# A change to a kernel

A Trainium2 kernel in raw Bass for eight cores. Each change is traced through the code before it is run; then its result is given, and at the end why.

## The inputs

From the reference program:

~~~python
D_MODEL = 1024
BATCH = 1
SEQ = 512
DEPTH = 1
CHUNK = 64
Q_BLOCK = 128
DSA_WIDTH = D_MODEL // 2
DSA_HEAD_DIM = 64
DSA_HEADS = DSA_WIDTH // DSA_HEAD_DIM
IDX_HEADS = 8
IDX_DIM = 64
TOPK_MAX = 256
HG_WIDTH = D_MODEL - DSA_WIDTH
HG_DK = 128
HG_HEADS = HG_WIDTH // HG_DK
HG_DV = HG_WIDTH // HG_HEADS
D_FF = ((8 * D_MODEL // 3 + 255) // 256) * 256
ALPHA = (2.0 * DEPTH) ** 0.25
BETA = (8.0 * DEPTH) ** -0.25
LN_EPS = 1e-5
RMS_EPS = 1e-6
SPLIT_SIZES = (DSA_WIDTH, DSA_WIDTH, DSA_WIDTH, IDX_HEADS * IDX_DIM, IDX_DIM, IDX_HEADS,
               HG_HEADS * HG_DK, HG_HEADS * HG_DK, HG_WIDTH, HG_WIDTH)
D_PROJ = sum(SPLIT_SIZES)
kernel_name = "hybrid_dsa_hgrn2_deepnorm_block"
_drawn_inputs = setup_inputs
def setup_inputs(seed: int = 0) -> dict:
    key = jax.random.key(seed)
    keys = jax.random.split(key, 16)
    f32 = jnp.float32
    x = jax.random.normal(keys[0], (BATCH, SEQ, D_MODEL), f32)
    col_scale = []
    for j, s in enumerate(SPLIT_SIZES):
        col_scale.append(jnp.full((s,), BETA if j in (2, 8) else 1.0, f32))
    col_scale = jnp.concatenate(col_scale)
    w_in = jax.random.normal(keys[1], (DEPTH, D_MODEL, D_PROJ), f32) * (D_MODEL ** -0.5) * col_scale
    w_out = jax.random.normal(keys[2], (DEPTH, D_MODEL, D_MODEL), f32) * (D_MODEL ** -0.5) * BETA
    hg_lb_logits = 0.1 * jax.random.normal(keys[3], (DEPTH + 1, HG_HEADS * HG_DK), f32)
    hg_norm_g = 1.0 + 0.02 * jax.random.normal(keys[4], (DEPTH, HG_WIDTH), f32)
    ln1_g = 1.0 + 0.02 * jax.random.normal(keys[5], (DEPTH, D_MODEL), f32)
    ln1_b = 0.02 * jax.random.normal(keys[6], (DEPTH, D_MODEL), f32)
    w_gate = jax.random.normal(keys[7], (DEPTH, D_MODEL, D_FF), f32) * (D_MODEL ** -0.5) * BETA
    w_up = jax.random.normal(keys[8], (DEPTH, D_MODEL, D_FF), f32) * (D_MODEL ** -0.5) * BETA
    w_down = jax.random.normal(keys[9], (DEPTH, D_FF, D_MODEL), f32) * (D_FF ** -0.5) * BETA
    ln2_g = 1.0 + 0.02 * jax.random.normal(keys[10], (DEPTH, D_MODEL), f32)
    ln2_b = 0.02 * jax.random.normal(keys[11], (DEPTH, D_MODEL), f32)
    return {"x": x, "w_in": w_in, "w_out": w_out, "hg_lb_logits": hg_lb_logits,
            "hg_norm_g": hg_norm_g, "ln1_g": ln1_g, "ln1_b": ln1_b, "w_gate": w_gate,
            "w_up": w_up, "w_down": w_down, "ln2_g": ln2_g, "ln2_b": ln2_b}
def setup_inputs(seed=0):
    import zlib
    import numpy as np
    out = dict(_drawn_inputs(seed))
    spreads = {}
    factors = {'hg_lb_logits': 3.249,
     'hg_norm_g': 8.0,
     'ln1_g': 2.694,
     'ln1_b': 2.732,
     'ln2_g': 2.921,
     'ln2_b': 2.83}
    for name, (base, spread) in spreads.items():
        noise = np.random.default_rng([zlib.crc32(name.encode()), seed]).standard_normal(out[name].shape)
        drawn = base * np.exp(spread * noise) if base else spread * noise
        out[name] = __import__('jax').numpy.asarray(drawn.astype(out[name].dtype))
    for name, factor in factors.items():
        out[name] = (out[name] * factor).astype(out[name].dtype)
    return out
~~~

## The kernel

This version passes the check below. Parts that the changes do not touch are left out, as marked.

~~~python
from contextlib import ExitStack
import concourse.bass as bass
from concourse import mybir
F32 = mybir.dt.float32
F32R = mybir.dt.float32r
I32 = mybir.dt.int32
ALU = mybir.AluOpType
ACT = mybir.ActivationFunctionType
CORES = 8
P = 128
SEQ, D = 512, 1024
OWN = SEQ // CORES
PRIOR = SEQ - OWN
TILES = SEQ // P
KT = D // P
HEADS, DH = 8, 64
PAIRS = HEADS // 2
TOPK = 128
HG = 4
CH = 64
PRIOR_CHUNKS = PRIOR // CH
# ... lines 22 to 25 left out
IDX_SCALE = (64 ** -0.5) * (8 ** -0.5)
# ... lines 27 to 29 left out
LEVELS = [32, 16, 8, 4, 2, 1]
NL = len(LEVELS)
# ... lines 32 to 34 left out
OWN_COLUMNS = ((1536, 2120), (0, 3656))
OUT_TILES = [4, 5, 6, 7, 0, 1, 2, 3]
# ... lines 37 to 44 stand in the diff
         + [("value", 3144, 0), ("value", 3144, 1)]
         + [("in", "dv", 1280, 256)]
         + [("out", i) for i in range(KT // 2)]
         + [("ffn", c, i) for c in range(len(CHUNKS)) for i in range(KT // ffn_tiles(c))]
# ... lines 49 to 54 stand in the diff
OUT0 = SLABS.index(("out", 0))
DOWN0 = SLABS.index(("down", 0))
# ... lines 57 to 63 stand in the diff
    if SLABS[m][:3] == ("in", "dk", 768):
        FREED.append((RING, DECAYED))
    if SLABS[m][:3] == ("in", "dv", 1024):
# ... lines 67 to 69 left out
    if SLABS[m][:3] == ("in", "dv", 1280):
        FREED += [(RING + 4 + i, m) for i in range(4)]
PLACES = RING + 8
def slot_of(n):
    return FREED[n][0]
def loaded(n):
    return 16 * sum(1 for m in range(1, n + 1) if slot_of(m) == slot_of(n))
# ... lines 77 to 82 stand in the diff
X1T_BANK = (7, 4, 2, 3)
AT_BANK = [2 * (h // 4) + h % 2 for h in range(HEADS)]
# ... lines 85 to 113 left out
def array_of(n):
    def name(m):
        kind = SLABS[m][0]
        return "ik" if SLABS[m][1] == "ik" else "in" if kind in ("own", "value") else kind
    return name(n), sum(1 for m in range(n) if name(m) == name(n))
def build(nc, xT, x_own, absent, columns, ln1_g, ln1_b, ln2_g, ln2_b, slabs, out):
    with ExitStack() as ctx:
        def sem(name):
            return ctx.enter_context(nc.semaphore(name))
        top = [16512]
        def at(name, shape, dt, offset):
            return nc.alloc_sbuf_tensor_at(name, shape, dt, offset=offset)
# ... lines 126 to 134 left out
        ident = keep("ident", [P, P])
        level_mask = keep("level_mask", [P, NL, CH // 2], I32)
        dist = keep("dist", [P, SEQ])
        gone = keep("gone", [P, SEQ])
# ... lines 139 to 146 left out
        iw2 = keep("iw2", [P, PAIRS])
# ... lines 148 to 151 left out
        chunk_sum = keep("chunk_sum", [P, HG, PRIOR_CHUNKS])
# ... lines 153 to 159 left out
        xT_hi = keep("xT_hi", [P, KT, SEQ], F32R)
        xT_lo = keep("xT_lo", [P, KT, SEQ], F32R)
        raw_at = top[0]
        ring = keep("ring", [P, RING, 2048])
# ... lines 164 to 169 stand in the diff
        kkT = keep("kkT", [P, HG, SEQ])
        G_at = top[0]
        GT = keep("GT", [P, HG, SEQ])
        yT_at = top[0]
# ... lines 174 to 181 left out
        ik2_at = top[0]
        ik2 = keep("ik2", [P, SEQ])
        score_at = top[0]
        score = keep("score", [P, SEQ])
        hq_at = top[0]
        hqT = keep("hqT", [P, HG, OWN])
        kk_own = keep("kk_own", [P, HG, OWN])
        G_own = keep("G_own", [P, HG, OWN])
        qgT = keep("qgT", [P, HG, OWN])
        AT_at = top[0]
        AT = keep("AT", [P, TILES, HG, OWN])
        AT_lo = at("AT_lo", [P, TILES, HG * OWN], F32R, AT_at)
        AT_hi = at("AT_hi", [P, TILES, HG * OWN], F32R, ik2_at)
        o_rms = keep("o_rms", [P, 2])
        hgT = keep("hgT", [P, HG, OWN])
        aT = keep("aT", [P, PAIRS, OWN])
        x_raw = at("x_raw", [P, KT, SEQ], F32, kk_at)
        keep_state = at("keep_state", [P, SEQ], F32, bm_at)
# ... lines 200 to 205 stand in the diff
        ik_hi = at("ik_hi", [P, SEQ], F32R, bm_at + 4096)
        iq_parts = at("iq_parts", [P, PAIRS, 2, OWN], F32R, bm_at + 6144)
        iq_hi = at("iq_hi", [P, PAIRS, OWN], F32R, score_at)
        own_n = at("own_n", [P, 512], F32, bm_at + 2048)
        x1 = at("x1", [P, 512], F32, hq_at + 2048)
# ... lines 211 to 220 left out
        ps = ctx.enter_context(nc.psum_tensor("ps", [P, 8, 512], F32))
        x_loaded = [sem(f"x_loaded{i}") for i in range(len(FIRST))]
        slab_loaded = [sem(f"slab_loaded{s}") for s in range(PLACES)]
        first_loaded = [sem(f"first_loaded{i}") for i in range(len(FIRST))]
# ... lines 225 to 230 stand in the diff
        unit_done, unit_out = sem("unit_done"), sem("unit_out")
        own_copied, own_ps, own_out = sem("own_copied"), sem("own_ps"), sem("own_out")
        iw_ready, ik_ready = sem("iw_ready"), sem("ik_ready")
        ik_hi_done, ik_lo_done, iq_step = sem("ik_hi_done"), sem("ik_lo_done"), sem("iq_step")
        idx_done, rel_done, acc_done, acc_shifted = (sem(s) for s in ("idx_done", "rel_done", "acc_done", "acc_shifted"))
        topk_step, mask_ready, mask_spread, bias_ready = (
            sem(s) for s in ("topk_step", "mask_ready", "mask_spread", "bias_ready"))
        lb_step, lb_exp = sem("lb_step"), sem("lb_exp")
        f_done, kk_done, ln_done, G_done = sem("f_done"), sem("kk_done"), sem("ln_done"), sem("G_done")
        suffix, own_kept, R_done, R_exp, kd_mul = (sem(s) for s in ("suffix", "own_kept", "R_done", "R_exp", "kd_mul"))
        prior_ps, prior_out = sem("prior_ps"), sem("prior_out")
        lev_sub, lev_exp, lev_mul, lev_ps, A_step = (
            sem(s) for s in ("lev_sub", "lev_exp", "lev_mul", "lev_ps", "A_step"))
        qg_exp, qg_mul = sem("qg_exp"), sem("qg_mul")
        A_hi_done, A_lo_done = sem("A_hi_done"), sem("A_lo_done")
# ... lines 246 to 253 left out
        stats_done, stats_spread = sem("stats_done"), sem("stats_spread")
        x1T_ps, x1T_act, x1T_dve, x1_step = sem("x1T_ps"), sem("x1T_act"), sem("x1T_dve"), sem("x1_step")
        silu_done, h_done, h_ps, hT_out = (sem(s) for s in ("silu_done", "h_done", "h_ps", "hT_out"))
        last_step, stored = sem("last_step"), sem("stored")
        block = ctx.enter_context(nc.Block())
        def raw(n):
            s = slot_of(n)
            return ring[:, s, :] if s < RING else more[s - RING][:]
# ... lines 262 to 276 stand in the diff
        @block.sync
        def _(sp):
            def load(n):
                before = FREED[n][1]
                if before == DECAYED:
                    sp.wait_ge(kd_mul, 1)
                elif before == LOGITS:
                    sp.wait_ge(qk_done, 2)
                elif before == TURNED:
                    sp.wait_ge(pT_done, PAIRS)
                elif before is not None:
                    wait_used(sp, before)
# ... lines 289 to 300 stand in the diff
            sp.dma_start(gone[0:OWN, :], absent.partition_broadcast(OWN).rearrange("p a s -> p (a s)")
                         ).then_inc(gone_loaded, 16)
            for n in range(OWN_SLABS[KT // 2], own_rows[0]):
                load(n)
            sp.wait_ge(lev_ps, 1)
            sp.dma_start(x1[:], x_own).then_inc(res_loaded, 16)
            for n in range(own_rows[0], parameters[0]):
                load(n)
            sp.wait_ge(unit_done, OF_KIND["y"][3] + 1)
            for t, v in ((g1, ln1_g), (b1, ln1_b), (g2, ln2_g), (b2, ln2_b)):
                for half in range(2):
                    sp.dma_start(t[OWN * half:OWN * (half + 1), :],
                                 v[:, 512 * half:512 * (half + 1)].partition_broadcast(OWN).rearrange("p a d -> p (a d)")
                                 ).then_inc(par_loaded, 16)
            for n in range(parameters[0], NS):
                load(n)
            sp.wait_ge(last_step, 2)
            sp.dma_start(out[:, 0:256], x1[:, 0:256]).then_inc(stored, 16)
            sp.wait_ge(stored, 32)
        @block.tensor
        def _(pe):
            mm, turn = nc.tensor.matmul, nc.tensor.transpose
            def three(o, a_hi, a_lo, b_hi, b_lo, first, end):
                mm(o, a_hi, b_hi, start=first, stop=False)
                mm(o, a_hi, b_lo, start=False, stop=False)
                return mm(o, a_lo, b_hi, start=False, stop=end)
            def keep_warm(count):
                for _ in range(count):
# ... lines 329 to 343 stand in the diff
                if kind == "y":
                    pe.wait_ge(A_lo_done, 1)
                    for part in range(2):
                        for i in range(TILES):
                            c = slice(i * 512 + (2 * u + part) * P, i * 512 + (2 * u + part + 1) * P)
                            last = three(ps[:, j % 2, 256 * part:256 * part + 256], hi[:, c], lo[:, c],
# ... lines 350 to 358 stand in the diff
                        for kt in range(KT):
                            c = slice(kt * 256, kt * 256 + 256)
                            last = three(ps[:, j % 2, 256 * part:256 * part + 256], xT_hi[:, kt, i * P:(i + 1) * P],
                                         xT_lo[:, kt, i * P:(i + 1) * P], hi[:, c], lo[:, c], kt == 0, kt == KT - 1)
                else:
                    for kt in tiles:
                        c = slice((2 * kt + u) * P, (2 * kt + u + 1) * P)
                        last = three(ps[:, j % 2, :], hi[:, c], lo[:, c], xT_hi[:, kt, :], xT_lo[:, kt, :],
                                     kt == 0, kt == KT - 1)
                if KT - 1 in tiles:
# ... lines 369 to 389 stand in the diff
                    for half in range(2):
                        last = mm(ps[OWN * half:OWN * (half + 1), o_bank, 0:cols], stationary,
                                  raw(n)[:, (2 * kk + half) * cols:(2 * kk + half + 1) * cols],
                                  start=first and kk == 0, stop=end and kk == len(rows) - 1)
                last.then_inc(slab_used, 1)
            def own_products(p, parts=range(KT // 2)):
# ... lines 396 to 401 stand in the diff
            def own_turned(p):
                pe.wait_ge(own_copied, p + 1)
                if p:
                    pe.wait_ge(own_out, HQ + 1)
                for g in range(4):
                    last = turn(ps[:, 3, g * P:(g + 1) * P], own_n[:, g * P:(g + 1) * P], ident[:])
                last.then_inc(own_ps, 1)
            def four_heads(keys, h0, done):
                for h in range(h0, h0 + 4):
                    a, b = DH * (h % 2), OWN * AT_HALF[h]
                    last = mm(ps[b:b + OWN, 4 + AT_BANK[h], :], own_q[a:a + DH, h // 2, :], keys(a, h // 2),
# ... lines 413 to 433 left out
            def levels():
# ... lines 435 to 439 left out
                for l, m in enumerate(LEVELS):
                    bank, c = (6, 256 + 128 * l) if l < 2 else (7, 128 * (l - 2))
                    for h in range(HG):
                        X = E[:, l, h, :]
# ... lines 444 to 480 left out
            def weighted_values(g):
                pe.wait_ge(pT_out, 2 * (g // 2) + 2)
                bank = 4 if g < 2 else 7
                pe.wait_ge(masked, 1 if g < 2 else PAIRS)
                pe.wait_ge(unit_out, OF_KIND["dv"][1 if g < 2 else 3] + 1)
                for j in range(TILES):
                    for h in (2 * g, 2 * g + 1):
                        b, q = OWN * (h % 2), OWN * AT_HALF[h]
                        last = mm(ps[b:b + OWN, bank, (g % 2) * OWN:(g % 2 + 1) * OWN], vN[:, j, h * DH:(h + 1) * DH],
                                  pT[:, AT_BANK[h], j, q:q + OWN], start=(j == 0), stop=(j == TILES - 1))
                last.then_inc(pv_done, 1)
            def mix(i):
# ... lines 493 to 496 left out
                    pe.wait_ge(aT_out, i - 1)
                beside(MIX_BANK, OUT0 + i, 512, [(hgT if i < 2 else aT)[:, kt % 4, :] for kt in OUT_TILES[2 * i:2 * i + 2]],
# ... lines 499 to 516 stand in the diff
            unit(dk[3])
            unit(dv[0])
# ... lines 519 to 555 left out
            def turn_hidden(c):
# ... lines 557 to 559 left out
                for b in range(CHUNKS[c][1] // P):
                    last = turn(ps[:, 4 + c % 2, OWN * b:OWN * (b + 1)], h_n[OWN:P, c % 2, b * P:(b + 1) * P],
# ... lines 562 to 573 left out
        def _(act):
            def cp(o, i, scale=1.0):
                return nc.scalar.activation(o, i, ACT.Copy, scale=scale)
# ... lines 577 to 609 stand in the diff
                    c = 256 * (g // 2)
                    if g == 0:
                        act.wait_ge(mask_ready, 1)
                    cp(vN[:, 2 * u:2 * u + 2, c:c + 256], src.rearrange("p (i f) -> p i f", i=2)).then_inc(unit_out, 1)
                else:
                    cp(yT[:, 2 * g:2 * g + 2, :], src.rearrange("p (i f) -> p i f", i=2)).then_inc(unit_out, 1)
            def own_copy(p):
                wait_used(act, OWN_SLABS[(p + 1) * KT // 2 - 1])
# ... lines 618 to 622 left out
            def to_heads(p, scale):
# ... lines 624 to 626 left out
                cp(own_q[:], turned_of(p), scale).then_inc(own_out, 1)
            def exps(g):
                act.wait_ge(masked, g + 1)
                nc.scalar.activation(probs[:, g, :], probs[:, g, :], ACT.Exp, bias=nmax[:, g:g + 1], scale=-1.0,
                                     accum_out=rsum[:, g:g + 1]).then_inc(exp_done, 1)
# ... lines 632 to 653 stand in the diff
                    act.wait_ge(acc_done, g - 1)
# ... lines 655 to 667 stand in the diff
            nc.scalar.activation(qgT[:], G_own[:], ACT.Exp).then_inc(qg_exp, 1)
            own_copy(1)
            act.wait_ge(lev_sub, 2 * NL)
            nc.scalar.activation(E[:], E[:], ACT.Exp).then_inc(lev_exp, 1)
            out_of(dk[2])
# ... lines 673 to 682 stand in the diff
            cp(AT[0:OWN, 3, :, :].rearrange("p h t -> p (h t)"), ps[0:OWN, 5, 256:512]).then_inc(prior_out, 1)
            act.wait_ge(prior_out, 1)
# ... lines 685 to 698 stand in the diff
            turned_p(1)
            wait_used(act, VALUE0 + 1)
            for g in range(2):
                last = nc.scalar.activation(o_sq[:, g, :], ps[:, 6, g * P:(g + 1) * P], ACT.Square,
                                            accum_out=o_rms[:, g:g + 1])
            last.then_inc(sq_done, 1)
# ... lines 705 to 754 left out
            act.dma_start(out[:, 256:512], x1[:, 256:512]).then_inc(stored, 16)
        @block.vector
        def _(dve):
# ... lines 758 to 766 stand in the diff
                                ).then_inc(lo_done, 1)
            V.memset(eps_ln[:], LN_EPS)
            V.memset(eps_rms[:], RMS_EPS)
# ... lines 770 to 784 stand in the diff
            V.tensor_tensor(lb_e[:], lb_l, lb_m[:].unsqueeze(1).broadcast_to([P, 2, HG]), ALU.subtract).then_inc(lb_step, 1)
            dve.wait_ge(lb_exp, 1)
            V.tensor_tensor(lb_m[:], lb_e[:, 0, :], lb_e[:, 1, :], ALU.add).then_inc(lb_step, 1)
            dve.wait_ge(lb_step, 3)
            V.reciprocal(lb_m[:], lb_m[:]).then_inc(lb_step, 1)
            dve.wait_ge(lb_step, 4)
# ... lines 791 to 803 stand in the diff
            dve.wait_ge(iq_step, 1)
            for odd in range(2):
                rows = slice(OWN * odd, OWN * (odd + 1))
# ... lines 807 to 813 stand in the diff
                if g == 0:
                    ins = V.tensor_scalar(acc[:], rel[:, 0, :], iw2[:, 0:1], None, ALU.mult)
                else:
                    dve.wait_ge(acc_done, g)
                    ins = V.scalar_tensor_tensor(out=acc[:], in0=rel[:, g % 2, :], scalar=iw2[:, g:g + 1], in1=acc[:],
                                                 op0=ALU.mult, op1=ALU.add)
                ins.then_inc(acc_done, 1)
            dve.wait_ge(acc_shifted, 1)
            dve.wait_ge(consts_ready, 1)
            V.tensor_tensor(score[0:OWN, :], acc[0:OWN, :], half_sum[0:OWN, :], ALU.add).then_inc(topk_step, 1)
            dve.wait_ge(topk_step, 1)
            dve.wait_ge(gone_loaded, 16)
            V.scalar_tensor_tensor(out=score[0:OWN, :], in0=gone[0:OWN, :], scalar=NEG, in1=score[0:OWN, :],
# ... lines 827 to 832 stand in the diff
                    dve.wait_ge(topk_step, t + 2)
                    if t % 2 == 0:
                        V.max(out=top8[0:OWN, :], in_=score[0:OWN, :]).then_inc(topk_step, 1)
                    else:
# ... lines 837 to 889 stand in the diff
                V.tensor_tensor_reduce(out=probs[:, g, :], in0=ps[:, 4 + g, :], in1=probs[:, g, :], scale=-1.0,
                                       scalar=3.0e38, op0=ALU.add, op1=ALU.min, accum_out=nmax[:, g:g + 1]
                                       ).then_inc(masked, 1)
            for g in range(PAIRS):
                dve.wait_ge(exp_done, g + 1)
# ... lines 895 to 901 stand in the diff
                                ).then_inc(o_normed, 1)
            dve.wait_ge(o_turned, 1)
            dve.wait_ge(hg_scaled, HG)
            V.tensor_tensor(hgT[:].rearrange("p h t -> p (h t)"), ps[:, 6, 256:512],
                            hgT[:].rearrange("p h t -> p (h t)"), ALU.mult).then_inc(r_step, 1)
            def residual(s):
                wait_used(dve, (OUT0 + KT // 2, NS)[s] - 1)
# ... lines 909 to 953 left out
        def _(pool):
# ... lines 955 to 974 left out
            g.tensor_tensor(xo[:], xT_hi[:, :, PRIOR:SEQ].bitcast(F32), xT_lo[:, :, PRIOR:SEQ].bitcast(F32), ALU.add
                            ).then_inc(xo_ready, 1)
            then(g.iota(dist[:], pattern=[[-1, SEQ]], base=PRIOR, channel_multiplier=1,
                        allow_small_or_imprecise_dtypes=True))
            then(g.tensor_scalar(dist[OWN:P, :], dist[OWN:P, :], -float(OWN), None, ALU.add))
            then(g.tensor_scalar(score[:], dist[:], 0.0, None, ALU.max))
            then(g.tensor_scalar(dist[:], dist[:], -1.0, 0.0, ALU.mult, ALU.max))
# ... lines 982 to 988 stand in the diff
                g.tensor_scalar(kkT[:, h, :], GT[:, h, :], -1.0, 1.0, ALU.mult, ALU.add).then_inc(kk_done, 1)
            G4 = GT[:].rearrange("p h (c t) -> p h c t", t=CH)
            pool.wait_ge(suffix, PRIOR_CHUNKS)
            pool.wait_ge(own_kept, 2)
            for h in range(HG):
# ... lines 994 to 999 stand in the diff
                ref = G1[:, :, m - 1:m].broadcast_to([P, HG * CH // (2 * m), m])
                g.tensor_tensor(e1, ref, G1, ALU.subtract).then_inc(lev_sub, 1)
                g.tensor_tensor(e2, G2, ref, ALU.subtract).then_inc(lev_sub, 1)
            pool.wait_ge(R_exp, 1)
            g.tensor_tensor(kkT[:, :, 0:PRIOR], GT[:, :, 0:PRIOR], kkT[:, :, 0:PRIOR], ALU.mult).then_inc(kd_mul, 1)
# ... lines 1005 to 1039 left out
        own = tokens[OWN * c:OWN * (c + 1)]
# ... lines 1041 to 1051 left out
~~~

## The check

Each version is built for the chip and then run in the instruction-level simulator with its race detector on. The run must end, and the outputs must be finite and agree with the reference within bounds. A version can fail by a data race, a semaphore race, a deadlock, NaN or inf, wrong values, a read of memory that it has not written, or a refusal by the build. The simulator fills memory that was never written with NaN and refuses most reads of bytes that still belong to an earlier tile. The race detector takes semaphore waits and drains, with what follows from them, as order. Queue order serves between TensorE's matmuls and transposes, except in the row-tile case below; on another engine it does not order a compute instruction's write after an earlier compute instruction's read, whatever the distance. It also counts as data races, when nothing orders them, two engines on one PSUM bank and 32-partition quadrant, reads included; two matmuls from different row tiles of one tiling mode into one bank and quadrant; and two Pool instructions in which different Q7 cores both read or both write the same 16 partitions, the cores being counted from each operand's start partition. A wait on an engine's compute instruction covers its earlier compute instructions. Most reads of SBUF or PSUM bytes last written under another tensor's name are refused, padding included.

## Change 1, to the kernel above

~~~diff
--- before.py
+++ after.py
@@ -37,8 +37,8 @@
 FFN_TILES = [0, 1, 4, 5, 2, 3, 6, 7]
 def ffn_tiles(c):
     return 2 * 512 // CHUNKS[c][1]
-SLABS = ([("in", "hf", 2632, 256), ("in", "ik", 2048, 72)]
-         + [("own", 0, 0), ("own", 0, 1), ("in", "hf", 2888, 256), ("own", 0, 2), ("own", 0, 3)]
+SLABS = ([("value", 2632, 0), ("value", 2632, 1), ("in", "ik", 2048, 72)]
+         + [("own", 0, i) for i in range(KT // 2)]
          + [("in", "dk", 512, 256)]
          + [("own", 1, i) for i in range(KT // 2)]
          + [("in", "dk", 768, 256), ("in", "dv", 1024, 256), ("x", "y", 0, 256), ("x", "y", 1, 256)]
@@ -49,6 +49,7 @@
          + [("down", q) for q in range(FT // 2)])
 NS = len(SLABS)
 NDOWN = FT // 2
+HF_SLABS = [0, 1]
 SPLIT = [n for n, s in enumerate(SLABS) if s[0] in ("in", "x")]
 OWN_SLABS = [n for n, s in enumerate(SLABS) if s[0] == "own"]
 VALUE0 = SLABS.index(("value", 3144, 0))
@@ -57,7 +58,7 @@
 FFN_SLABS = [[n for n, s in enumerate(SLABS) if s[:2] == ("ffn", c)] for c in range(len(CHUNKS))]
 RING = 11
 DECAYED, LOGITS, TURNED = "decayed", "logits", "turned"
-USED = sorted(range(NS), key=lambda n: n + 2.5 * (n == SPLIT[2]))
+USED = list(range(NS))
 FREED = [(s, None) for s in range(RING)]
 for m in USED:
     FREED.append((FREED[m][0], m))
@@ -77,6 +78,7 @@
 UNITS = [(k, u, SLABS[n][1]) for k, n in enumerate(SPLIT) for u in range(2 if SLABS[n][3] == 256 else 1)]
 OF_KIND = {kind: [j for j, v in enumerate(UNITS) if v[2] == kind] for _, _, kind in UNITS}
 NU = len(UNITS)
+IK_BANK, IW_BANK = 4, 5
 MIX_BANK, DOWN_BANK = 5, 6
 FIRST = [(0, 1), (1, 2), (2, 4), (4, 6), (6, 8)]
 PIECE_OF = [i for i, (a, b) in enumerate(FIRST) for _ in range(a, b)]
@@ -164,6 +166,7 @@
         ring_lo = at("ring_lo", [P, RING, 2048], F32R, raw_at)
         w_hi_at = top[0]
         w_hi = keep("w_hi", [P, 2, 2048], F32R)
+        w_hi_flat = w_hi[:].rearrange("p k c -> p (k c)")
         xo_at = top[0]
         xo = keep("xo", [P, KT, OWN])
         kk_at = top[0]
@@ -200,6 +203,7 @@
         rel = at("rel", [P, 2, SEQ], F32, v_at)
         acc = at("acc", [P, SEQ], F32, v_at + 4096)
         half_sum = at("half_sum", [P, SEQ], F32, v_at + 6144)
+        ik_w = at("ik_w", [P, KT * P], F32R, yT_at)
         E = at("E", [P, NL, HG, OWN], F32, yT_at)
         pT = at("pT", [P, PAIRS, TILES, P], F32, kk_at)
         ik_lo = at("ik_lo", [P, SEQ], F32R, ik2_at)
@@ -225,6 +229,7 @@
         first_hi, first_lo = sem("first_hi"), sem("first_lo")
         small_loaded, gone_loaded, res_loaded, par_loaded = (
             sem(s) for s in ("small_loaded", "gone_loaded", "res_loaded", "par_loaded"))
+        hf_done, hf_out, iw_done = sem("hf_done"), sem("hf_out"), sem("iw_done")
         hi_done, lo_done, slab_used = sem("hi_done"), sem("lo_done"), sem("slab_used")
         const_step, ident_ready, consts_ready = sem("const_step"), sem("ident_ready"), sem("consts_ready")
         xT_hi_done, xT_lo_done, xo_ready = (sem(s) for s in ("xT_hi_done", "xT_lo_done", "xo_ready"))
@@ -262,15 +267,21 @@
         def wait_slab(eng, n):
             eng.wait_ge(slab_loaded[slot_of(n)], loaded(n))
         def wait_used(eng, n):
-            if n in SPLIT:
+            if n in HF_SLABS:
+                eng.wait_ge(hf_done, HG)
+            elif n == SPLIT[0]:
+                eng.wait_ge(iw_done, 1)
+            elif n in SPLIT:
                 eng.wait_ge(unit_done, sum(1 for k, _, _ in UNITS if SPLIT[k] <= n))
             else:
-                eng.wait_ge(slab_used, sum(1 for m in range(n + 1) if m not in SPLIT))
+                eng.wait_ge(slab_used, sum(1 for m in range(n + 1) if m not in SPLIT and m not in HF_SLABS))
         def ik_raw(n):
             return raw(n)[:, 0:KT * 72].rearrange("p (k c) -> p k c", c=72)[:, :, 0:DH]
         def ik_parts(w):
-            v = w[:, 0:KT * P].rearrange("p (k c) -> p k c", c=P)
+            v = w.rearrange("p (k c) -> p k c", c=P)
             return v[:, :, 0:DH], v[:, :, DH:P]
+        def unit_bank(j):
+            return IK_BANK if UNITS[j][2] == "ik" else j % 2
         def blocks(t, m):
             v = t.rearrange("p h (b t) -> p (h b) t", t=2 * m)
             return v[:, :, 0:m], v[:, :, m:2 * m]
@@ -289,12 +300,12 @@
                 name, row = array_of(n)
                 size = slabs[name].shape[2]
                 sp.dma_start(raw(n)[:, 0:size], slabs[name][row]).then_inc(slab_loaded[slot_of(n)], 16)
-            first = slabs[array_of(0)[0]][0]
+            name, row = array_of(0)
             for i, (a, b) in enumerate(FIRST):
-                sp.dma_start(raw(0)[:, 256 * a:256 * b], first[:, 256 * a:256 * b]).then_inc(first_loaded[i], 16)
+                c = slice(512 * (a % 4), 512 * (a % 4 + b - a))
+                sp.dma_start(raw(a // 4)[:, c], slabs[name][row + a // 4][:, c]).then_inc(first_loaded[i], 16)
                 sp.dma_start(x_raw[:, a:b, :], xT[:, a:b, :]).then_inc(x_loaded[i], 16)
             sp.dma_start(small_t[:], columns).then_inc(small_loaded, 16)
-            load(1)
             own_rows, parameters = ([n for n, f in enumerate(FREED[:NS]) if f[1] == e] for e in (LOGITS, VALUE0 + 1))
             for n in range(2, OWN_SLABS[KT // 2]):
                 load(n)
@@ -329,15 +340,10 @@
                     mm(ps[:, 1, 0:P], ident[:], ident[:], start=True, stop=True)
             def unit(j, tiles=range(KT)):
                 k, u, kind = UNITS[j]
-                n = SPLIT[k]
-                s = slot_of(n)
-                if kind == "ik":
-                    wait_slab(pe, n)
-                    pe.wait_ge(xo_ready, 1)
-                    for kt in range(KT):
-                        mm(ps[0:OWN, 4, 0:8], xo[:, kt, :], raw(n)[:, kt * 72 + DH:kt * 72 + 72],
-                           start=kt == 0, stop=kt == KT - 1)
-                pe.wait_ge(lo_done, k)
+                s = slot_of(SPLIT[k])
+                pe.wait_ge(lo_done, k + 1)
+                if kind == "dk":
+                    pe.wait_ge(hf_out, HG)
                 if j >= 2:
                     pe.wait_ge(unit_out, j - 1)
                 hi, lo = w_hi[:, k % 2, :], ring_lo[:, s, :]
@@ -350,9 +356,9 @@
                                          AT_hi[:, i, :], AT_lo[:, i, :], i == 0, i == TILES - 1)
                 elif kind == "ik":
                     for kt in range(KT):
-                        both = hi[:, kt * P:(kt + 1) * P]
-                        mm(ps[:, j % 2, :], both, xT_hi[:, kt, :], start=kt == 0, stop=False)
-                        last = mm(ps[:, j % 2, :], both, xT_lo[:, kt, :], start=False, stop=kt == KT - 1)
+                        both = ik_w[:, kt * P:(kt + 1) * P]
+                        mm(ps[:, IK_BANK, :], both, xT_hi[:, kt, :], start=kt == 0, stop=False)
+                        last = mm(ps[:, IK_BANK, :], both, xT_lo[:, kt, :], start=False, stop=kt == KT - 1)
                 elif kind == "dv":
                     for part in range(2):
                         i = 2 * u + part
@@ -369,21 +375,30 @@
                     last.then_inc(unit_done, 1)
             def first_units():
                 for kt in range(KT):
-                    for u in range(2):
-                        c = slice((2 * kt + u) * P, (2 * kt + u + 1) * P)
-                        if u == 0:
-                            pe.wait_ge(first_hi, PIECE_OF[kt] + 1)
-                            pe.wait_ge(xT_hi_done, kt + 1)
-                        mm(ps[:, u, :], w_hi[:, 0, c], xT_hi[:, kt, :], start=kt == 0, stop=False)
-                    for u in range(2):
-                        c = slice((2 * kt + u) * P, (2 * kt + u + 1) * P)
-                        if u == 0:
-                            pe.wait_ge(first_lo, PIECE_OF[kt] + 1)
-                            pe.wait_ge(xT_lo_done, kt + 1)
-                        mm(ps[:, u, :], ring_lo[:, 0, c], xT_hi[:, kt, :], start=False, stop=False)
-                        last = mm(ps[:, u, :], w_hi[:, 0, c], xT_lo[:, kt, :], start=False, stop=kt == KT - 1)
+                    c = [slice(512 * kt + P * h, 512 * kt + P * (h + 1)) for h in range(HG)]
+                    low = ring_lo[:, kt // 4, :]
+                    cl = [slice(512 * (kt % 4) + P * h, 512 * (kt % 4) + P * (h + 1)) for h in range(HG)]
+                    pe.wait_ge(first_hi, PIECE_OF[kt] + 1)
+                    pe.wait_ge(xT_hi_done, kt + 1)
+                    if kt < KT - 1:
+                        for h in range(HG):
+                            mm(ps[:, h, :], w_hi_flat[:, c[h]], xT_hi[:, kt, :], start=kt == 0, stop=False)
+                    pe.wait_ge(first_lo, PIECE_OF[kt] + 1)
+                    pe.wait_ge(xT_lo_done, kt + 1)
+                    for h in range(HG):
                         if kt == KT - 1:
-                            last.then_inc(unit_done, 1)
+                            mm(ps[:, h, :], w_hi_flat[:, c[h]], xT_hi[:, kt, :], start=False, stop=False)
+                        mm(ps[:, h, :], low[:, cl[h]], xT_hi[:, kt, :], start=False, stop=False)
+                        last = mm(ps[:, h, :], w_hi_flat[:, c[h]], xT_lo[:, kt, :], start=False, stop=kt == KT - 1)
+                        if kt == KT - 1:
+                            last.then_inc(hf_done, 1)
+            def index_weights():
+                wait_slab(pe, SPLIT[0])
+                pe.wait_ge(xo_ready, 1)
+                for kt in range(KT):
+                    last = mm(ps[0:OWN, IW_BANK, 0:8], xo[:, kt, :], raw(SPLIT[0])[:, kt * 72 + DH:kt * 72 + 72],
+                              start=kt == 0, stop=kt == KT - 1)
+                last.then_inc(iw_done, 1)
             def beside(o_bank, n, cols, rows, first, end):
                 wait_slab(pe, n)
                 for kk, stationary in enumerate(rows):
@@ -396,6 +411,8 @@
                 pe.wait_ge(xo_ready, 1)
                 if p:
                     pe.wait_ge(own_copied, p)
+                else:
+                    pe.wait_ge(hf_out, HG)
                 for i in parts:
                     beside(2, OWN_SLABS[p * KT // 2 + i], 512, [xo[:, kt, :] for kt in (2 * i, 2 * i + 1)],
                            i == 0, i == KT // 2 - 1)
@@ -499,18 +516,15 @@
                        i == 0, i == KT // 2 - 1)
             pe.wait_ge(ident_ready, 1)
             keep_warm(7)
-            hf, dk, dv, y = (OF_KIND[kind] for kind in ("hf", "dk", "dv", "y"))
+            dk, dv, y = (OF_KIND[kind] for kind in ("dk", "dv", "y"))
             first_units()
             unit(OF_KIND["ik"][0])
-            own_products(0, range(0, 3))
-            unit(hf[2], range(0, 4))
-            own_products(0, range(3, 4))
-            unit(hf[2], range(4, KT))
+            index_weights()
+            own_products(0)
+            unit(dk[0])
             own_turned(0)
-            unit(hf[3])
+            unit(dk[1])
             index()
-            unit(dk[0])
-            unit(dk[1])
             own_products(1)
             unit(dk[2])
             own_turned(1)
@@ -577,33 +591,33 @@
             def split_hi(k):
                 n = SPLIT[k]
                 wait_slab(act, n)
-                if k >= 2:
+                if k >= 3:
                     wait_used(act, SPLIT[k - 2])
+                elif k:
+                    act.wait_ge(hf_done, HG)
                 if SLABS[n][1] == "ik":
-                    ins = cp(ik_parts(w_hi[:, k % 2, :])[0], ik_raw(n))
+                    ins = cp(ik_parts(ik_w[:])[0], ik_raw(n))
                 else:
                     ins = cp(w_hi[:, k % 2, :], raw(n))
                 ins.then_inc(hi_done, 1)
             for i, (a, b) in enumerate(FIRST):
-                cols = slice(256 * a, 256 * b)
+                cols = slice(512 * (a % 4), 512 * (a % 4 + b - a))
                 act.wait_ge(first_loaded[i], 16)
-                cp(w_hi[:, 0, cols], raw(0)[:, cols]).then_inc(first_hi, 1)
+                cp(w_hi[:, a // 4, cols], raw(a // 4)[:, cols]).then_inc(first_hi, 1)
                 act.wait_ge(x_loaded[i], 16)
                 for kt in range(a, b):
                     cp(xT_hi[:, kt, :], x_raw[:, kt, :]).then_inc(xT_hi_done, 1)
-            split_hi(1)
+            split_hi(0)
             act.wait_ge(lb_step, 2)
             nc.scalar.activation(lb_e[:], lb_e[:], ACT.Exp).then_inc(lb_exp, 1)
             def out_of(j):
                 k, u, kind = UNITS[j]
                 act.wait_ge(unit_done, j + 1)
                 g = OF_KIND[kind].index(j)
-                src = ps[:, j % 2, :]
+                src = ps[:, unit_bank(j), :]
                 if kind == "ik":
-                    cp(ik2[0:OWN, :], ps[0:OWN, j % 2, :])
-                    cp(half_sum[0:OWN, :], ps[OWN:P, j % 2, :]).then_inc(unit_out, 1)
-                elif kind == "hf":
-                    nc.scalar.activation(kkT[:, g, :], src, ACT.Sigmoid).then_inc(unit_out, 1)
+                    cp(ik2[0:OWN, :], src[0:OWN, :])
+                    cp(half_sum[0:OWN, :], src[OWN:P, :]).then_inc(unit_out, 1)
                 elif kind == "dk":
                     cp(kT[:, g, :], src).then_inc(unit_out, 1)
                 elif kind == "dv":
@@ -632,22 +646,27 @@
             def turned_p(g):
                 act.wait_ge(pT_done, g + 1)
                 cp(pT[:, g, :, :].rearrange("p j q -> p (j q)"), ps[:, 2 + g % 2, :]).then_inc(pT_out, 1)
-            hf, dk, dv, y = (OF_KIND[kind] for kind in ("hf", "dk", "dv", "y"))
-            out_of(hf[0])
-            out_of(hf[1])
-            split_hi(2)
+            dk, dv, y = (OF_KIND[kind] for kind in ("dk", "dv", "y"))
+            for h in range(HG):
+                act.wait_ge(hf_done, h + 1)
+                nc.scalar.activation(kkT[:, h, :], ps[:, h, :], ACT.Sigmoid).then_inc(hf_out, 1)
             out_of(OF_KIND["ik"][0])
+            act.wait_ge(iw_done, 1)
             for half in range(2):
-                last = cp(iw2[OWN * half:OWN * (half + 1), :], ps[0:OWN, 4, half:8:2], IDX_SCALE)
+                last = cp(iw2[OWN * half:OWN * (half + 1), :], ps[0:OWN, IW_BANK, half:8:2], IDX_SCALE)
             last.then_inc(iw_ready, 1)
             act.wait_ge(ik_ready, 2)
             cp(ik_hi[:], ik2[:]).then_inc(ik_hi_done, 1)
+            split_hi(1)
+            for h in range(HG):
+                act.wait_ge(kk_done, h + 1)
+                nc.scalar.activation(GT[:, h, :], GT[:, h, :], ACT.Ln).then_inc(ln_done, 1)
             own_copy(0)
-            out_of(hf[2])
+            out_of(dk[0])
             to_heads(IQ, 1.0)
             cp(hqT[:], turned_of(HQ)).then_inc(own_out, 1)
-            split_hi(3)
-            out_of(hf[3])
+            split_hi(2)
+            out_of(dk[1])
             for g in range(PAIRS):
                 act.wait_ge(idx_done, g + 1)
                 if g >= 2:
@@ -655,13 +674,7 @@
                 nc.scalar.activation(rel[:, g % 2, :], ps[:, 4 + g, :], ACT.Relu).then_inc(rel_done, 1)
             act.wait_ge(acc_done, PAIRS)
             cp(half_sum[0:OWN, :], acc[OWN:P, :]).then_inc(acc_shifted, 1)
-            split_hi(4)
-            for h in range(HG):
-                act.wait_ge(kk_done, h + 1)
-                nc.scalar.activation(GT[:, h, :], GT[:, h, :], ACT.Ln).then_inc(ln_done, 1)
-            out_of(dk[0])
-            out_of(dk[1])
-            split_hi(5)
+            split_hi(3)
             act.wait_ge(R_done, HG)
             nc.scalar.activation(GT[:, :, 0:PRIOR], GT[:, :, 0:PRIOR], ACT.Exp).then_inc(R_exp, 1)
             act.wait_ge(own_kept, 2)
@@ -673,10 +686,8 @@
             to_heads(DQ, DH ** -0.5)
             nc.scalar.activation(hgT[:], turned_of(HGATE), ACT.Silu).then_inc(own_out, 1)
             out_of(dk[3])
-            split_hi(6)
+            split_hi(4)
             out_of(dv[0])
-            act.wait_ge(mask_ready, 2)
-            cp(gone[OWN:P, :], gone[0:OWN, :]).then_inc(mask_spread, 1)
             act.wait_ge(prior_ps, 1)
             cp(AT[:, 0:2, :, :].rearrange("p i h t -> p (i h t)"), ps[:, 4, :])
             cp(AT[:, 2, :, :].rearrange("p h t -> p (h t)"), ps[:, 5, 0:256])
@@ -685,14 +696,16 @@
             act.wait_ge(A_step, 1 + NL)
             cp(AT_hi[:], AT[:].rearrange("p i h t -> p i (h t)")).then_inc(A_hi_done, 1)
             out_of(dv[1])
-            split_hi(7)
+            split_hi(5)
+            act.wait_ge(mask_ready, 2)
+            cp(gone[OWN:P, :], gone[0:OWN, :]).then_inc(mask_spread, 1)
             out_of(y[0])
             exps(0)
             exps(1)
             out_of(y[1])
             exps(2)
             exps(3)
-            split_hi(8)
+            split_hi(6)
             out_of(y[2])
             out_of(y[3])
             turned_p(0)
@@ -758,9 +771,9 @@
             V = nc.vector
             def split_lo(k):
                 n = SPLIT[k]
-                dve.wait_ge(hi_done, k)
+                dve.wait_ge(hi_done, k + 1)
                 if SLABS[n][1] == "ik":
-                    hi, lo = ik_parts(w_hi[:, k % 2, :])
+                    hi, lo = ik_parts(ik_w[:])
                     V.tensor_tensor(lo, ik_raw(n), hi.bitcast(F32), ALU.subtract).then_inc(lo_done, 1)
                     return
                 V.tensor_tensor(ring_lo[:, slot_of(n), :], raw(n), w_hi[:, k % 2, :].bitcast(F32), ALU.subtract
@@ -770,15 +783,15 @@
             for h in range(HEADS):
                 V.memset(neg_slope[OWN * AT_HALF[h]:OWN * AT_HALF[h] + OWN, AT_BANK[h]:AT_BANK[h] + 1], -(2.0 ** -(h + 1)))
             for i, (a, b) in enumerate(FIRST):
-                cols = slice(256 * a, 256 * b)
+                cols = slice(512 * (a % 4), 512 * (a % 4 + b - a))
                 dve.wait_ge(first_hi, i + 1)
-                V.tensor_tensor(ring_lo[:, 0, cols], raw(0)[:, cols], w_hi[:, 0, cols].bitcast(F32), ALU.subtract
+                V.tensor_tensor(ring_lo[:, a // 4, cols], raw(a // 4)[:, cols], w_hi[:, a // 4, cols].bitcast(F32), ALU.subtract
                                 ).then_inc(first_lo, 1)
                 for kt in range(a, b):
                     dve.wait_ge(xT_hi_done, kt + 1)
                     V.tensor_tensor(xT_lo[:, kt, :], x_raw[:, kt, :], xT_hi[:, kt, :].bitcast(F32), ALU.subtract
                                     ).then_inc(xT_lo_done, 1)
-            split_lo(1)
+            split_lo(0)
             dve.wait_ge(small_loaded, 16)
             V.tensor_tensor(lb_m[:], lb_l[:, 0, :], lb_l[:, 1, :], ALU.max).then_inc(lb_step, 1)
             dve.wait_ge(lb_step, 1)
@@ -791,13 +804,30 @@
             V.tensor_tensor(lb[:], lb_e[:, 0, :], lb_m[:], ALU.mult).then_inc(lb_step, 1)
             dve.wait_ge(lb_step, 5)
             V.tensor_scalar(one_lb[:], lb[:], -1.0, 1.0, ALU.mult, ALU.add).then_inc(lb_step, 1)
-            split_lo(2)
             dve.wait_ge(unit_out, OF_KIND["ik"][0] + 1)
             V.tensor_tensor(ik2[OWN:P, :], ik2[0:OWN, :], half_sum[0:OWN, :], ALU.add).then_inc(ik_ready, 1)
             dve.wait_ge(ik_ready, 1)
             V.tensor_tensor(ik2[0:OWN, :], ik2[0:OWN, :], half_sum[0:OWN, :], ALU.add).then_inc(ik_ready, 1)
             dve.wait_ge(ik_hi_done, 1)
             V.tensor_tensor(ik_lo[:], ik2[:], ik_hi[:].bitcast(F32), ALU.subtract).then_inc(ik_lo_done, 1)
+            split_lo(1)
+            G4 = GT[:].rearrange("p h (c t) -> p h c t", t=CH)
+            for h in range(HG):
+                dve.wait_ge(ln_done, h + 1)
+                dve.wait_ge(consts_ready, 1)
+                V.tensor_tensor_scan(out=GT[:, h, :], data0=keep_state[:], data1=GT[:, h, :], initial=0.0,
+                                     op0=ALU.mult, op1=ALU.add).then_inc(G_done, 1)
+            dve.wait_ge(G_done, HG)
+            V.tensor_copy(G_own[:], GT[:, :, PRIOR:SEQ]).then_inc(own_kept, 1)
+            dve.wait_ge(kk_done, HG)
+            V.tensor_copy(kk_own[:], kkT[:, :, PRIOR:SEQ]).then_inc(own_kept, 1)
+            for t, c in enumerate(reversed(range(PRIOR_CHUNKS))):
+                if t == 0:
+                    ins = V.tensor_copy(chunk_sum[:, :, c], G4[:, :, c, CH - 1])
+                else:
+                    dve.wait_ge(suffix, t)
+                    ins = V.tensor_tensor(chunk_sum[:, :, c], chunk_sum[:, :, c + 1], G4[:, :, c, CH - 1], ALU.add)
+                ins.then_inc(suffix, 1)
             dve.wait_ge(own_out, IQ + 1)
             dve.wait_ge(consts_ready, 1)
             V.tensor_copy(iq_hi[:], own_q[:]).then_inc(iq_step, 1)
@@ -807,7 +837,7 @@
                 V.tensor_copy(iq_parts[0:OWN, :, odd, :], iq_hi[rows, :, :]).then_inc(iq_step, 1)
                 V.tensor_tensor(iq_parts[OWN:P, :, odd, :], own_q[rows, :, :], iq_hi[rows, :, :].bitcast(F32), ALU.subtract
                                 ).then_inc(iq_step, 1)
-            split_lo(3)
+            split_lo(2)
             dve.wait_ge(iw_ready, 1)
             for g in range(PAIRS):
                 dve.wait_ge(rel_done, g + 1)
@@ -827,6 +857,23 @@
                                    op0=ALU.mult, op1=ALU.add).then_inc(topk_step, 1)
             dve.wait_ge(topk_step, 2)
             V.tensor_scalar(gone[0:OWN, :], gone[0:OWN, :], FAR, None, ALU.mult).then_inc(mask_ready, 1)
+            def spread_levels():
+                dve.wait_ge(lev_ps, 1)
+                V.copy_predicated(out=AT[OWN:P, TILES - 1, :, :],
+                                  mask=ident[OWN:P, OWN:P].bitcast(I32).unsqueeze(1).broadcast_to([OWN, HG, OWN]),
+                                  data=ps[OWN:P, 6, 0:256].rearrange("p (h t) -> p h t", t=OWN)).then_inc(A_step, 1)
+                for l, m in enumerate(LEVELS):
+                    bank, c = (6, 256 + 128 * l) if l < 2 else (7, 128 * (l - 2))
+                    dve.wait_ge(A_step, l + 1)
+                    dst = AT[OWN:P, TILES - 1, :, :].rearrange("p h (b t) -> p h b t", t=2 * m)[:, :, :, m:2 * m]
+                    msk = level_mask[OWN:P, l, :].rearrange("p (b t) -> p b t", t=m).unsqueeze(1
+                          ).broadcast_to([OWN, HG, CH // (2 * m), m])
+                    src = ps[OWN:P, bank, c:c + 128].rearrange("p (h b t) -> p h b t", h=HG, t=m)
+                    V.copy_predicated(out=dst, mask=msk, data=src).then_inc(A_step, 1)
+            def low_scores():
+                dve.wait_ge(A_hi_done, 1)
+                V.tensor_tensor(AT_lo[:], AT[:].rearrange("p i h t -> p i (h t)"), AT_hi[:].bitcast(F32), ALU.subtract
+                                ).then_inc(A_lo_done, 1)
             taken = [0]
             def select_keys(count):
                 for t in range(taken[0], min(taken[0] + count, TOPK // 4)):
@@ -837,53 +884,24 @@
                         V.match_replace(out=score[0:OWN, :], in_to_replace=top8[0:OWN, :], in_values=score[0:OWN, :],
                                         imm_value=TAKEN).then_inc(topk_step, 1)
                 taken[0] += count
-            select_keys(6)
-            G4 = GT[:].rearrange("p h (c t) -> p h c t", t=CH)
-            for h in range(HG):
-                dve.wait_ge(ln_done, h + 1)
-                dve.wait_ge(consts_ready, 1)
-                V.tensor_tensor_scan(out=GT[:, h, :], data0=keep_state[:], data1=GT[:, h, :], initial=0.0,
-                                     op0=ALU.mult, op1=ALU.add).then_inc(G_done, 1)
+            split_lo(3)
+            select_keys(21)
             split_lo(4)
-            split_lo(5)
-            dve.wait_ge(G_done, HG)
-            V.tensor_copy(G_own[:], GT[:, :, PRIOR:SEQ]).then_inc(own_kept, 1)
-            dve.wait_ge(kk_done, HG)
-            V.tensor_copy(kk_own[:], kkT[:, :, PRIOR:SEQ]).then_inc(own_kept, 1)
-            for t, c in enumerate(reversed(range(PRIOR_CHUNKS))):
-                if t == 0:
-                    ins = V.tensor_copy(chunk_sum[:, :, c], G4[:, :, c, CH - 1])
-                else:
-                    dve.wait_ge(suffix, t)
-                    ins = V.tensor_tensor(chunk_sum[:, :, c], chunk_sum[:, :, c + 1], G4[:, :, c, CH - 1], ALU.add)
-                ins.then_inc(suffix, 1)
+            select_keys(7)
+            spread_levels()
+            select_keys(2)
+            low_scores()
             select_keys(TOPK)
             dve.wait_ge(topk_step, 2 + TOPK // 4)
             dve.wait_ge(mask_ready, 1)
             V.tensor_scalar(score[0:OWN, :], score[0:OWN, :], TAKEN, FAR, ALU.not_equal, ALU.mult).then_inc(bias_ready, 1)
             dve.wait_ge(bias_ready, 1)
             V.tensor_tensor(gone[0:OWN, :], score[0:OWN, :], gone[0:OWN, :], ALU.add).then_inc(mask_ready, 1)
-            split_lo(6)
-            dve.wait_ge(lev_ps, 1)
-            V.copy_predicated(out=AT[OWN:P, TILES - 1, :, :],
-                              mask=ident[OWN:P, OWN:P].bitcast(I32).unsqueeze(1).broadcast_to([OWN, HG, OWN]),
-                              data=ps[OWN:P, 6, 0:256].rearrange("p (h t) -> p h t", t=OWN)).then_inc(A_step, 1)
-            for l, m in enumerate(LEVELS):
-                bank, c = (6, 256 + 128 * l) if l < 2 else (7, 128 * (l - 2))
-                dve.wait_ge(A_step, l + 1)
-                dst = AT[OWN:P, TILES - 1, :, :].rearrange("p h (b t) -> p h b t", t=2 * m)[:, :, :, m:2 * m]
-                msk = level_mask[OWN:P, l, :].rearrange("p (b t) -> p b t", t=m).unsqueeze(1
-                      ).broadcast_to([OWN, HG, CH // (2 * m), m])
-                src = ps[OWN:P, bank, c:c + 128].rearrange("p (h b t) -> p h b t", h=HG, t=m)
-                V.copy_predicated(out=dst, mask=msk, data=src).then_inc(A_step, 1)
-            dve.wait_ge(A_hi_done, 1)
-            V.tensor_tensor(AT_lo[:], AT[:].rearrange("p i h t -> p i (h t)"), AT_hi[:].bitcast(F32), ALU.subtract
-                            ).then_inc(A_lo_done, 1)
             dve.wait_ge(mask_spread, 1)
             for g in range(PAIRS):
                 V.scalar_tensor_tensor(out=probs[:, g, :], in0=dist[:], scalar=neg_slope[:, g:g + 1], in1=gone[:],
                                        op0=ALU.mult, op1=ALU.add).then_inc(bias_ready, 1)
-            split_lo(7)
+            split_lo(5)
             for g in range(PAIRS):
                 dve.wait_ge(qk_done, g // 2 + 1)
                 dve.wait_ge(bias_ready, 2 + g)
@@ -895,7 +913,7 @@
                 V.reciprocal(rinv[:, g:g + 1], rsum[:, g:g + 1]).then_inc(rinv_done, 1)
                 dve.wait_ge(rinv_done, g + 1)
                 V.tensor_scalar(probs[:, g, :], probs[:, g, :], rinv[:, g:g + 1], None, ALU.mult).then_inc(normed, 1)
-            split_lo(8)
+            split_lo(6)
             dve.wait_ge(rms_done, 1)
             for g in range(2):
                 V.tensor_scalar(o_n[:, g, :], ps[:, 6, g * P:(g + 1) * P], o_rms[:, g:g + 1], None, ALU.mult
@@ -982,7 +1000,7 @@
             g.tensor_tensor(dist[:], dist[:], score[:], ALU.add).then_inc(consts_ready, 1)
             pool.wait_ge(lb_step, 6)
             for h in range(HG):
-                pool.wait_ge(unit_out, OF_KIND["hf"][h] + 1)
+                pool.wait_ge(hf_out, h + 1)
                 g.tensor_scalar(GT[:, h, :], kkT[:, h, :], one_lb[:, h:h + 1], lb[:, h:h + 1], ALU.mult, ALU.add
                                 ).then_inc(f_done, 1)
                 pool.wait_ge(f_done, h + 1)
@@ -994,6 +1012,7 @@
                 g.tensor_tensor(G4[:, h, 0:PRIOR_CHUNKS, :],
                                 chunk_sum[:, h, :].unsqueeze(2).broadcast_to([P, PRIOR_CHUNKS, CH]),
                                 G4[:, h, 0:PRIOR_CHUNKS, :], ALU.subtract).then_inc(R_done, 1)
+            pool.wait_ge(lo_done, 4)
             for l, m in enumerate(LEVELS):
                 G1, G2 = blocks(G_own[:], m)
                 e1, e2 = blocks(E[:, l, :, :], m)
~~~

### Trace

**Step 1. The hunks, in order.**
- SLABS: the hf columns 2632..3143 become two "value" slabs at the head, ik becomes slab 2, own 0 becomes slabs 3-6. HF_SLABS = [0, 1] is added.
- USED becomes the plain order; this feeds FREED, slots and load waits.
- IK_BANK = 4, IW_BANK = 5. New views w_hi_flat and ik_w (at yT_at).
- New semaphores hf_done, hf_out, iw_done. wait_used gains branches. ik_parts changes its argument. unit_bank is added.
- sync: the first pieces now cover raw(0) and raw(1), counted on first_loaded; `load(1)` is removed.
- tensor: unit waits `lo_done, k + 1`; first_units accumulates four heads in banks 0-3; index_weights is separate; the unit order changes.
- scalar: split numbering, hf sigmoids from banks 0-3, Ln moved early, mask spread moved late.
- vector: split numbering, scan and suffix sums moved early, levels and low scores placed between key selections.
- gpsimd: waits on hf_out; a new `pool.wait_ge(lo_done, 4)` before E.

**Step 2. Slab and unit numbers.** Slabs: 0,1 value(hf); 2 ik; 3-6 own 0; 7 dk 512; 8-11 own 1; 12 dk 768; 13 dv 1024; 14,15 y; 16,17 value 3144; 18 dv 1280. SPLIT = [2, 7, 12, 13, 14, 15, 18], k = 0..6. UNITS: j=0 ik, 1-2 dk, 3-4 dk, 5-6 dv, 7-10 y, 11-12 dv. The split_hi and split_lo calls run k = 0..6 on both engines, so the numbering is complete. OF_KIND has no "hf" now, and every printed use of it is removed.

**Step 3. Do the first pieces address the right bytes?** array_of(0) gives ("in", 0) and slab 1 gives row 1. Piece (0,1): c = 0:512 of raw(0). Piece (2,4): 1024:2048 of raw(0). Piece (4,6): a % 4 = 0, so 0:1024 of raw(1). Piece (6,8): 1024:2048 of raw(1). ACT writes w_hi[:, a // 4, cols], and PE reads w_hi_flat at 512*kt + 128*h; kt=4 begins at 2048, which is w_hi[:, 1, 0]. ring_lo uses kt // 4 and kt % 4. All agree. Each matmul is 128 stationary columns by 512 moving columns into one bank, which is legal.

**Step 4. first_units accumulation.** At kt=0 each bank gets start=True. At kt=7 the high product moves into the second loop, before the low ones. The last matmul of head h has stop=True and increments hf_done, so it reaches 4. The four groups sit in four banks, so no clearing crosses between groups. keep_warm's bank 1 write precedes on the same queue and is cleared by the start.

**Step 5. Does ACT meet PE in a bank?** Sigmoid h reads bank h after hf_done h+1. PE next writes bank 4 (ik), then bank 5 (iw). own_products(0) waits hf_out 4 before bank 2, and dk[0] waits hf_out 4 before bank 1. own_turned(0) into bank 3 comes later on PE than that wait. out_of(ik) reads bank 4 after unit_done 1, while PE writes bank 5. The bodies of index and prior products are partly left out; nothing is claimed about them.

**Step 6. Memory reuse at yT_at and kk_at.** x_raw occupies 16 KiB from kk_at, which is kkT plus GT, and ends at yT_at. ik_w takes 4096 bytes past that, so no overlap. kkT is overwritten after hf_done, which depends on every xT_lo. E overwrites ik_w after lo_done 4; that follows split_hi(3), which waits for the units of slab 7, and these follow the ik unit on PE. Ordered. ik_w is fully written: ACT fills the hi columns and DVE the lo columns before lo_done 1.

**Step 7. w_hi reuse.** split_hi(1) writes w_hi[:, 1] and split_hi(2) writes w_hi[:, 0], both after hf_done 4, the last PE read of both halves. split_hi(3) waits for slab 7's units. In order.

**Step 8. Slots after the first round.** FREED begins with (0..10, None). The loop appends (FREED[m][0], m): m=0 gives FREED[11] = (0, 0), m=1 gives FREED[12] = (1, 1), m=2 gives FREED[13] = (2, 2). The special appends begin only after m=12. load(11) and load(12) wait hf_done 4, and load(13) waits iw_done 1. These orders cover all readers of slots 0, 1 and 2.

**Step 9. Do the load counts still match those slots?** The formula is unchanged:
`return 16 * sum(1 for m in range(1, n + 1) if slot_of(m) == slot_of(n))`.
It omits slab 0 because slab 0 is counted on first_loaded. Slab 1 is now loaded the same way, by `.then_inc(first_loaded[i], 16)`, and `load(1)` is gone. The explicit loads start at `range(2, ...)`.
- Slot 0, slab 11: m=11 only, so 16; one load gives 16. Matches.
- Slot 2, slab 13: m=2 and 13, so 32; load(2) and load(13) give 32. Matches.
- Slot 1, slab 12: m=1 and 12, so 32; only load(12) increments slab_loaded[1], giving 16. It does not match.

**Step 10. Who waits for slab 12?** SPLIT[2] = 12. ACT runs split_hi(2) after `cp(hqT[:], turned_of(HQ))`, and its first instruction is `wait_slab(act, n)`, that is slab_loaded[1] >= 32. The next load into slot 1 is FREED[23] = (1, 12), whose wait_used(12) needs unit_done 5 (ik and four dk units). Units j=3 and 4 need lo_done 3, which DVE gives after hi_done 3, which is split_hi(2) itself. The cycle closes: ACT waits for a second load, SP for the dk units, PE for DVE, and DVE for ACT. No other printed line increments slab_loaded[1].

**Step 11. Remaining moved blocks.** DVE's scans wait ln_done, and ACT issues the Ln calls before own_copy(0), so that chain does not itself wait on own products. Pool's kk work waits hf_out and lb_step 6, both produced early. iq_parts and own_n lie 6144 and 2048 bytes past bm_at; keep_state occupies the first 2048, so the earlier scan does not touch them. copy_predicated, AT_lo and mask spreading lie beyond the stall.

**Step 12. Weighing.** Everything up to split_hi(2) closes in the printed lines: no unordered access, no unwritten read and no illegal operand. The missing 16 on slab_loaded[1] occurs on every schedule. The forecast is that the kernel builds, runs through the index preparation, and then stops with ACT waiting for 32 on a semaphore that holds at most 16.

Verdict before the run: it deadlocks (chance of passing: 3 in 100).

### Result

The version deadlocked.

~~~text
DeadlockException: Deadlock detected!
simulate(): machine quiescent with 18 timeline(s) still parked — deadlock:
  core 0 I-1408: parked on SemWait { wait: SyncWait { sync_type: semaphore, id: 106, ant_name: Some("slab_loaded1"), wait_mode: sem_ge_imm, wait_value: Some(32), wait_reg: None }, receive_overhead_ns: 4 }
  core 0 I-1651: parked on SemWait { wait: SyncWait { sync_type: semaphore, id: 138, ant_name: Some("hi_done"), wait_mode: sem_ge_imm, wait_value: Some(3), wait_reg: None }, receive_overhead_ns: 7 }
  core 0 I-178: parked on SemWait { wait: SyncWait { sync_type: semaphore, id: 147, ant_name: Some("unit_done"), wait_mode: sem_ge_imm, wait_value: Some(5), wait_reg: None }, receive_overhead_ns: 0 }
  core 0 I-1931: parked on SemWait { wait: SyncWait { sync_type: semaphore, id: 139, ant_name: Some("lo_done"), wait_mode: sem_ge_imm, wait_value: Some(4), wait_reg: None }, receive_overhead_ns: 35 }
[cut]
~~~

## Trying a fix

Step 9 found this fault and step 10 its cycle: slab_loaded1 is parked at 32, while load(12) supplies the only 16. The printed waits on hi_done 3, unit_done 5 and lo_done 4 follow. loaded must begin at slab 2, since first_loaded counts slabs 0 and 1.

~~~diff
--- before.py
+++ after.py
@@ -75,5 +75,5 @@
     return FREED[n][0]
 def loaded(n):
-    return 16 * sum(1 for m in range(1, n + 1) if slot_of(m) == slot_of(n))
+    return 16 * sum(1 for m in range(2, n + 1) if slot_of(m) == slot_of(n))
 UNITS = [(k, u, SLABS[n][1]) for k, n in enumerate(SPLIT) for u in range(2 if SLABS[n][3] == 256 else 1)]
 OF_KIND = {kind: [j for j, v in enumerate(UNITS) if v[2] == kind] for _, _, kind in UNITS}
~~~

Slab 12 then waits for 16 and slab 23 for 32, which equals the loads made into slot 1; other slots keep their counts, and no printed line calls wait_slab for slab 0 or 1. The remaining risk is a second fault behind the stall, in the moved level and mask work or in left-out PE products. The printed waits there close, so passing is likely. Chance of passing: 84 in 100.

The patched version failed with a data race.

~~~text
RaceCondition: Single-core race (core 0)
WRITE(AT_hi_92) without proper synchronization with prior op READ(score_85) which is DVE instruction #98, but this WRITE is only synchronized with DVE instructions through #97.
Prior Instruction I-1747 : DVE Max wait:S[topk_step]>=30 out=[dt.float32@top8_60_set:[[8, 64], [1, 8]]] in=[dt.float32@score_85_set:[[512, 64], [1, 512]]]  update:S[topk_step]++1
Current Instruction I-1456 : ACT Activation wait:S[A_step]>=7 out=[dt.float32r@AT_hi_92_set:[[1024, 128], [1, 1024]]] in=[dt.float32@AT_90_set:[[1024, 128], [1, 1024]], 0, 1, 0] func=ActivationFunctionType.Copy  update:S[A_hi_done]++1
~~~

### A second try, on top of the first

The first fault is gone; another that it hid now shows. ACT writes AT_hi after A_step 7 while DVE's Max still has to read score. AT_hi starts at ik2_at and takes 4 x 256 x 4 = 4096 bytes: 2048 of ik2, then 2048 of score. The change put spread_levels() and low_scores() before select_keys(TOPK), so A_step 7 no longer follows the selection, and the write would also destroy unselected scores. A repair can put the AT_hi write after the last read of score, which mask_ready 2 marks. DVE must then call low_scores() after that increment, or its wait on A_hi_done would close a cycle. Moving AT_hi elsewhere would rest on left-out allocations. spread_levels() can stay, since it writes only AT.

~~~diff
--- before.py
+++ after.py
@@ -695,4 +695,5 @@
             act.wait_ge(prior_out, 1)
             act.wait_ge(A_step, 1 + NL)
+            act.wait_ge(mask_ready, 2)
             cp(AT_hi[:], AT[:].rearrange("p i h t -> p i (h t)")).then_inc(A_hi_done, 1)
             out_of(dv[1])
@@ -890,6 +891,4 @@
             select_keys(7)
             spread_levels()
-            select_keys(2)
-            low_scores()
             select_keys(TOPK)
             dve.wait_ge(topk_step, 2 + TOPK // 4)
@@ -898,4 +897,5 @@
             dve.wait_ge(bias_ready, 1)
             V.tensor_tensor(gone[0:OWN, :], score[0:OWN, :], gone[0:OWN, :], ALU.add).then_inc(mask_ready, 1)
+            low_scores()
             dve.wait_ge(mask_spread, 1)
             for g in range(PAIRS):
~~~

mask_ready 2 covers every earlier DVE instruction, so AT_hi follows all reads of score. DVE reaches it without A_hi_done, and ACT gives A_hi_done before it needs another DVE result, so no new cycle closes. The selection still takes 32 steps, as 28 plus the remaining 4. The risk is a further overlap in left-out allocations or PE order, since the run stopped at its first race. Chance of passing: 85 in 100.

The patched version passed the check.

The run confirms the count for slot 1 and the order of the `AT_hi` write after the last read of `score`; the patched version was not run on a chip. Both faults are cured. Given up are the early place of `low_scores()` and the early `AT_hi` write: on ACT, `out_of(dv[1])` and `split_hi(5)` now queue behind the wait for `mask_ready` 2. The other place to mend is the address of `AT_hi`, clear of `score`.

## Why change 1 failed

The deciding rule comes from the code: `loaded(n)` must count exactly the loads that raise its slot's semaphore. Before the change its range left out slab 0 alone, which was right, because `load(1)` still raised `slab_loaded[1]`. On a chip the first fault would hang as well, since nothing ever supplies the second 16 (not run).

The second fault has its own rule: two names at overlapping addresses need order between the last read under one and the first write under the other. `AT_hi` begins at `ik2_at` and reaches over `score`. Before the change DVE ran `select_keys(TOPK)` and the last read of `score` first, then the level code that raises `A_step`. ACT's wait on `A_step` therefore protected `score` as well.

The trace in hindsight. Steps 9 and 10 decided the first failure, and both hold.

Step 5 left the `index` and prior bodies open as unprinted; the patched version passes with those bodies unchanged.

Step 11 set the code beyond the stall aside and so missed the second fault. Step 6 checked the reuse at `yT_at` and `kk_at`, but the printed line that places `AT_hi` at `ik2_at` needed the same check. `spread_levels()` comes after 28 of the 32 selection steps, so nothing orders the ACT write after the last four. The last two would even come surely after it, since `low_scores()` waits for `A_hi_done` ahead of `select_keys(TOPK)`. The patched version keeps `spread_levels()` early and holds back the `AT_hi` write and `low_scores()`.

To carry over. When a change moves one more slab from the common load path to separately counted pieces, recount every cumulative wait on that slot's semaphore, including its first reuse. When it moves work ahead of reads that used to come first, recheck every buffer placed over what those reads still need.
